# A change to a kernel

A Trainium2 kernel in raw Bass. Each change is traced through the code before it is run; then its result is given, and at the end why.

## The inputs

From the reference program:

~~~python
D_MODEL = 1024
BATCH = 1
SEQ = 512
DEPTH = 2
HEAD_DIM = 64
SB_HEADS = 8
SWA_HEADS = 8
SWA_KV_HEADS = 2
SWA_GROUP = SWA_HEADS // SWA_KV_HEADS
WINDOW = 128
BLOCK = 128
D_FF = 4 * D_MODEL
ROPE_THETA = 10000.0
EPS = 1e-6
NEG = -1e30
SB_W = SB_HEADS * HEAD_DIM
SWA_Q_W = SWA_HEADS * HEAD_DIM
SWA_KV_W = SWA_KV_HEADS * HEAD_DIM
MIX_W = SB_W + SWA_Q_W
IN_W = 3 * SB_W + SWA_Q_W + 2 * SWA_KV_W
kernel_name = "hybrid_stickbreak_swa_sink_block"
_drawn_inputs = setup_inputs
def setup_inputs(seed: int = 0) -> dict:
    key = jax.random.key(seed)
    ks = jax.random.split(key, 12)
    f32 = jnp.float32
    x = jax.random.normal(ks[0], (BATCH, SEQ, D_MODEL), f32)
    positions = jnp.arange(SEQ, dtype=jnp.int32)
    attn_norm = 1.0 + 0.02 * jax.random.normal(ks[1], (DEPTH, D_MODEL), f32)
    w_in = jax.random.normal(ks[2], (DEPTH, D_MODEL, IN_W), f32) * D_MODEL ** -0.5
    sb_norm = 1.0 + 0.02 * jax.random.normal(ks[3], (DEPTH, SB_W), f32)
    swa_norm = 1.0 + 0.02 * jax.random.normal(ks[4], (DEPTH, SWA_Q_W), f32)
    sinks = 0.5 * jax.random.normal(ks[5], (DEPTH, SWA_HEADS), f32)
    w_out = jax.random.normal(ks[6], (DEPTH, MIX_W, D_MODEL), f32) * MIX_W ** -0.5
    mlp_norm = 1.0 + 0.02 * jax.random.normal(ks[7], (DEPTH, D_MODEL), f32)
    w_up = jax.random.normal(ks[8], (DEPTH, D_MODEL, D_FF), f32) * D_MODEL ** -0.5
    w_down = jax.random.normal(ks[9], (DEPTH, D_FF, D_MODEL), f32) * D_FF ** -0.5
    final_norm = 1.0 + 0.02 * jax.random.normal(ks[10], (D_MODEL,), f32)
    return {"x": x, "positions": positions, "attn_norm": attn_norm, "w_in": w_in,
            "sb_norm": sb_norm, "swa_norm": swa_norm, "sinks": sinks, "w_out": w_out,
            "mlp_norm": mlp_norm, "w_up": w_up, "w_down": w_down, "final_norm": final_norm}
def setup_inputs(seed=0):
    import zlib
    import numpy as np
    out = dict(_drawn_inputs(seed))
    spreads = {}
    factors = {'sb_norm': 4.692,
     'swa_norm': 4.351,
     'sinks': 6.128,
     'mlp_norm': 2.934,
     'final_norm': 2.931}
    for name, (base, spread) in spreads.items():
        noise = np.random.default_rng([zlib.crc32(name.encode()), seed]).standard_normal(out[name].shape)
        drawn = base * np.exp(spread * noise) if base else spread * noise
        out[name] = jnp.asarray(drawn.astype(out[name].dtype))
    for name, factor in factors.items():
        out[name] = (out[name] * factor).astype(out[name].dtype)
    return out
~~~

## The kernel

This version passes the check below. Parts that the changes do not touch are left out, as marked.

~~~python
from contextlib import ExitStack
import numpy as np
import concourse.bass as bass
from concourse import mybir
F32 = mybir.dt.float32
F32R = mybir.dt.float32r
I32 = mybir.dt.int32
ALU = mybir.AluOpType
ACT = mybir.ActivationFunctionType
AX = mybir.AxisListType
P = 128
DM = 1024
T = 512
DEPTH = 2
DH = 64
SB_HEADS, SWA_HEADS, KV_HEADS = 8, 8, 2
SB_W, SWA_W = SB_HEADS * DH, SWA_HEADS * DH
PAIRS = SB_HEADS // 2
D_FF = 4 * DM
EPS = 1e-6
NEG = -1e30
THETA = 10000.0
KC = DM // P
NB = T // P
SCALE = DH ** -0.5
IN_TILES = 18
OUT_PACKS = KC // 2
QUARTERS = 4
SWA_OUT, SB_OUT = IN_TILES, IN_TILES + OUT_PACKS
MLP_AT = IN_TILES + 2 * OUT_PACKS
PACKS = MLP_AT + QUARTERS * 2 * KC
SPLIT_SLOTS = 4
RAW_SLOTS = 2
AHEAD = SPLIT_SLOTS - 1
GAINS = KC + KC + KC
SWA_TILE = IN_TILES
SB_TILE = SWA_TILE + KC
MLP_TILE = SB_TILE + KC
CLOSING = (KC - 2, KC - 1)
STORES = [[(0, c) for c in range(0, KC, 2)] + [(1, 0), (1, 4)], [(1, 2), (1, 6)]]
HALF = T // 2
DENSE = MLP_TILE + QUARTERS * 2 * KC
TILES_0 = [
    ("sbk", 0), ("sbq", 0), ("swq", 0), ("swq", 1), ("sbv", 0), ("swk", 0), ("swv", 0), ("sbq", 1),
    ("sbk", 1), ("swq", 2), ("swq", 3), ("sbv", 1), ("sbk", 2), ("sbq", 2), ("sbk", 3), ("sbv", 2),
    ("sbq", 3), ("sbv", 3),
]
TILES_1 = [
    ("sbq", 0), ("swq", 0), ("swk", 0), ("swq", 1), ("sbv", 0), ("sbk", 0), ("swv", 0), ("sbq", 1),
    ("sbk", 1), ("swq", 2), ("swq", 3), ("sbk", 2), ("sbv", 1), ("sbq", 2), ("sbk", 3), ("sbv", 2),
    ("sbv", 3), ("sbq", 3),
]
COLUMN_BLOCK = {"sbq": 0, "sbk": 4, "sbv": 8, "swq": 12, "swk": 16, "swv": 17}
Z_AT = {0: 0, 1: 512, 3: 896, 2: 1024}
Z_LEN = {j: T - P * j for j in range(NB)}
Z_ALL = sum(Z_LEN.values())
LAST_HEAD = SB_HEADS - 1
PIECE_BLOCKS = ((1, 2, 3), (0,))
PIECE_SUMS = [sorted(((j, jj) for j in blocks for jj in range(j, NB)), key=lambda pair: pair[1]) for blocks in PIECE_BLOCKS]
PIECE_LAST = (2, 0)
PIECE_COLUMNS = (slice(Z_AT[1], Z_ALL), slice(0, Z_AT[1]))
PIECES = 2 * SB_HEADS
# ... lines 63 to 105 left out
    def __init__(self, tiles, order):
        self.tiles = tiles
        self.tile_of = {kind: t for t, kind in enumerate(tiles)}
        self.steps = [(word.rstrip("0123456789"), int(word.lstrip("ABCDEFGHKLMNOPQRSTUVWX")))
                      for word in order.split()]
        self.w_use = self.numbered("WS", "WT", "NA", "NW", "NS")
        self.w_norm = {"attention": self.w_use["NA", 0], "swa": self.w_use["NW", 0], "sb": self.w_use["NS", 0],
                       "mlp": len(self.w_use)}
        self.o_use = self.numbered("BA", "WA")
        self.th_use, self.tl_use, self.vl_use = self.numbered("TH"), self.numbered("TL"), self.numbered("VL")
        self.vt_use, self.re_use = self.numbered("VT"), self.numbered("RE")
        self.scaled = self.numbered("TE", "RA")
    def numbered(self, *kinds):
        return {s: n for n, s in enumerate(x for x in self.steps if x[0] in kinds)}
PLANS = [Plan(TILES_0, ORDER_0), Plan(TILES_1, ORDER_1)]
W_USES = len(PLANS[0].w_use) + 1
O_USES = len(PLANS[0].o_use)
QK_TILES, V_TILES = len(PLANS[0].th_use), len(PLANS[0].vl_use)
ROPE_TILES = len(PLANS[0].re_use)
SCALES = len(PLANS[0].scaled)
SWA_STEPS = SWA_HEADS // 4 * NB
SWA_CHUNKS = SWA_HEADS // 2
NORMS = {"attention": 0, "swa": 1, "sb": 2, "mlp": 3}
assert all(p.w_norm["attention"] < p.w_norm["swa"] < p.w_norm["sb"] for p in PLANS)
CREDIT = SPLIT_SLOTS
SPLIT_AT = {0: (MLP_AT - 1, MLP_AT), 2: (MLP_AT + 1,), 4: (MLP_AT + 2,)}
ADDS = KC - 1
START, PASSES = 0, 2 * DEPTH
FULL_AT = [0] + [KC + ADDS * k for k in range(PASSES)]
ADDED_AT = [0, 0]
for k in range(1, PASSES):
    ADDED_AT.append(ADDED_AT[-1] + (ADDS if k % 2 else ADDS - 1))
TWO_PI = 2 * np.pi
ROUND = 1.5 * 2.0 ** 23
PI_BELOW = 3.1415925
def pieces(value, bits, n):
    out = []
    for _ in range(n):
        unit = 2.0 ** (np.floor(np.log2(abs(value))) - bits + 1)
        out.append(float(np.round(value / unit) * unit))
        value -= out[-1]
    return out
TWO_PI_PARTS = pieces(TWO_PI, 12, 3)
def slot_of(p):
    return p % SPLIT_SLOTS
def last_tile(p):
    if p < 0:
        return p
    if p < IN_TILES:
        return p
    if p < MLP_AT:
        return SWA_TILE + 2 * (p - SWA_OUT) + 1
    return MLP_TILE + p - MLP_AT
def free_after(p):
    return last_tile(p - SPLIT_SLOTS)
def build(nc, x_in, positions, weights, gains_in, sinks_in, inv_freq_in, out):
    with ExitStack() as ctx:
        def sb(name, shape, dtype=F32):
            return ctx.enter_context(nc.sbuf_tensor(name, shape, dtype))
        def sem(name):
            return ctx.enter_context(nc.semaphore(name))
        Z3 = ctx.enter_context(nc.psum_tensor("Z", [P, 3, T], F32))
        O = ctx.enter_context(nc.psum_tensor("O", [P, T], F32))
        DW = ctx.enter_context(nc.psum_tensor("DW", [P, 4, T], F32))
        D, W = DW[:, 0:2, :], DW[:, 2:4, :]
        z_main = Z3[:, :, :].rearrange("p a b -> p (a b)")[:, 0:Z_ALL]
        z_last = DW[:, 1:4, :].rearrange("p a b -> p (a b)")[:, 0:Z_ALL]
        Z = [z_last if n == LAST_HEAD else z_main for n in range(SB_HEADS)]
# ... lines 174 to 195 left out
        rms_a = sb("rms_a", [P, T])
# ... lines 197 to 229 left out
        def v_part(kind, j, f):
            heads = vsw[:, :, :, :] if kind == "swv" else vst[:, j % 2]
            return heads.rearrange("p j a d -> p (j a) d")[:, :, f * DH:(f + 1) * DH]
        def qk_part(kind, j, f):
            return {"swq": qsw[:, j % 2, f]}[kind]
        def head(a):
            return slice(a * DH, (a + 1) * DH)
        def gain_of(l, i):
            return gains[:, l * GAINS + i:l * GAINS + i + 1]
        work0, work1 = work[:, 0, 0:T], work[:, 0, T:2 * T]
        count, turns, theta = Z3[:, 0, :], cos[:, :], sin[:, :]
        sq_w = rms_w[:, :].rearrange("p (s i t) -> p s i t", s=2, i=2)
        scratch = {"swa": (flat_probs[:, 0:T], flat_probs[:, T:2 * T])}
        posi = work[:, 1, 2 * P:2 * P + T].bitcast(I32)
        first_half = [slice(0, KC // 2), slice(KC // 2, KC)]
        columns = [slice(h * HALF, (h + 1) * HALF) for h in range(2)]
        closing_bank = [[D[:, (MLP_TILE + KC + d + 1) % 2, 0:HALF] for d in CLOSING],
                        [Z3[:, i, 0:HALF] for i in range(2)]]
        raw_in = [sem(f"raw_in{i}") for i in range(RAW_SLOTS)]
        x_loaded = [sem(f"x_loaded{c}") for c in range(KC)]
        positions_loaded, sinks_loaded, gains_loaded, out_stored = map(sem, (
            "positions_loaded", "sinks_loaded", "gains_loaded", "out_stored"))
        raw_half, w_half_hi, w_half, gained = map(sem, ("raw_half", "w_half_hi", "w_half", "gained"))
        tile_done, half_done, vt_done, w_full, z_full, zx_full, o_full = map(sem, (
            "tile_done", "half_done", "vt_done", "w_full", "z_full", "zx_full", "o_full"))
        (w_hi, kf_hi, v_hi, sb_ln, sb_hi, z_drained, sb_ahi, swa_exp, pt_hi, o_moved, n_ln, n_exp, mw_hi, mb_hi, x_hi,
         sq_full, mlp_relu, mlp_hi, trig, kf_moved, swa_sq) = map(sem, (
             "w_hi", "kf_hi", "v_hi", "sb_ln", "sb_hi", "z_drained", "sb_ahi", "swa_exp", "pt_hi", "o_moved",
             "n_ln", "n_exp", "mw_hi", "mb_hi", "x_hi", "sq_full", "mlp_relu", "mlp_hi", "trig", "kf_moved", "swa_sq"))
        (d_drained, scaled, qk_ready, v_ready, w_drained, sb_sp, sb_split, swa_max, swa_rcp, pt_ready,
         o_drained, swa_o, sb_o, mw_norm, mw_ready, mb_ready, x_full, xa_ready, xm_ready, mlp_sq, u_ready, angle,
         start_summed, y_ready) = map(sem, (
             "d_drained", "scaled", "qk_ready", "v_ready", "w_drained", "sb_sp", "sb_split",
             "swa_max", "swa_rcp", "pt_ready", "o_drained", "swa_o", "sb_o", "mw_norm", "mw_ready", "mb_ready",
             "x_full", "xa_ready", "xm_ready", "mlp_sq", "u_ready", "angle",
             "start_summed", "y_ready"))
        (w_ready, sb_alo, masks, sq_added, start_added, swa_p, swa_summed, turned_sin) = map(sem, (
            "w_ready", "sb_alo", "masks", "sq_added", "start_added", "swa_p", "swa_summed", "turned_sin"))
        x_dram = x_in.rearrange("(c p) t -> p c t", p=P)
        out_dram = out.rearrange("(c p) t -> p c t", p=P)
        block = ctx.enter_context(nc.Block())
        @block.sync
        def _(sp_):
            sp_.dma_start(raw[:, 0, first_half[0]], weights[0][:, 0:KC // 2 * P]).then_inc(raw_half, 16)
            sp_.dma_start(x[:, 1], x_dram[:, 1]).then_inc(x_loaded[1], 16)
            sp_.dma_start(raw[:, 0, first_half[1]], weights[0][:, KC // 2 * P:]).then_inc(raw_in[0], 16)
            for c in range(3, KC):
                sp_.dma_start(x[:, c], x_dram[:, c]).then_inc(x_loaded[c], 16)
            sp_.dma_start(raw[:, 1], weights[1]).then_inc(raw_in[1], 16)
            sp_.dma_start(posi, positions.partition_broadcast(P)).then_inc(positions_loaded, 16)
            sp_.dma_start(inv_freq[:, :], inv_freq_in).then_inc(positions_loaded, 16)
            sp_.dma_start(sinks[:, :], sinks_in.partition_broadcast(P)).then_inc(sinks_loaded, 16)
            def load(at, n):
                sp_.wait_ge(w_ready, at + n + 1)
                sp_.dma_start(raw[:, n % RAW_SLOTS], weights[bass.ds(at + n + RAW_SLOTS, 1)].rearrange(
                    "a p k -> p (a k)")).then_inc(raw_in[n % RAW_SLOTS], 16)
            for n in range(AHEAD):
                sp_.wait_ge(w_ready, n + 1)
                sp_.dma_start(raw[:, n % RAW_SLOTS], weights[n + RAW_SLOTS]).then_inc(raw_in[n % RAW_SLOTS], 16)
            for l, plan in enumerate(PLANS):
                for step, n in plan.steps:
                    if step == "CL":
                        load(l * PACKS, n)
                last = l == DEPTH - 1
                with sp_.Fori(MLP_AT // 2 - 1, PACKS // 2 - 2 if last else (PACKS + AHEAD - 1) // 2) as i:
                    for n in (1, 2):
                        load(l * PACKS + i * RAW_SLOTS, n)
                if last:
                    load(l * PACKS, PACKS - AHEAD)
            for n in range(RAW_SLOTS):
                sp_.wait_ge(raw_in[n], PACKS // 2 * DEPTH * 16)
            for h, c in STORES[0]:
                sp_.wait_ge(y_ready, h * KC + c + 2)
                sp_.dma_start(out_dram[:, c:c + 2, columns[h]], x[:, c:c + 2, columns[h]]).then_inc(out_stored, 16)
            sp_.wait_ge(out_stored, 16 * KC)
        @block.tensor
        def _(pe):
            def products(slot, bank, rhs, chunks, at0, first, last, ready=None):
                for i, c in enumerate(chunks):
                    if ready is not None:
                        ready(c)
                    k, start, stop = at0 + i, first and i == 0, last and i == len(chunks) - 1
                    pe.matmul(bank, w[:, slot, 0, k], rhs[:, 0, c], start=start, stop=False)
                    pe.matmul(bank, w[:, slot, 0, k], rhs[:, 1, c], start=False, stop=False)
                    mm = pe.matmul(bank, w[:, slot, 1, k], rhs[:, 0, c], start=False, stop=stop)
                return mm
            def take(l, p, tile, q=0):
                pe.wait_ge(w_ready, l * PACKS + q * 2 * KC + p + 1)
                pe.wait_ge(d_drained, l * DENSE + q * 2 * KC + tile + 1)
            def add_norm(squares, start, stop):
                return pe.matmul(W[:, 0, :], minus_one[:, :].bitcast(F32), squares, start=start, stop=stop)
            def norm_sum(k):
                pe.wait_ge(sq_added, ADDED_AT[k] + ADDS - 1)
                add_norm(acc[:, 0, :], True, False)
                pe.wait_ge(sq_full, FULL_AT[k] + ADDS)
                add_norm(sq[1], False, True).then_inc(w_full, 1)
            pe.sem_inc(tile_done, CREDIT)
            for l, plan in enumerate(PLANS):
                for step, n in plan.steps:
                    if step == "T":
                        def ready(i):
                            pe.wait_ge(xa_ready, l * KC + i + 1)
                        if l == 0 and n == 0:
                            pe.wait_ge(w_half, 1)
                        else:
                            pe.wait_ge(w_ready, l * PACKS + n + 1)
                        if n < 2 or n > 5:
                            pe.wait_ge(d_drained, l * DENSE + n + 1)
# ... lines 338 to 340 left out
                    elif step == "U":
                        def ready(i):
                            pe.wait_ge(xa_ready, l * KC + i + 1)
                        if l == 0 and n == 0:
                            pe.wait_ge(w_ready, 1)
                        products(slot_of(l * PACKS + n), tile_bank[n], xa, range(KC // 2, KC), KC // 2, False, True,
                                 ready if n == 0 else None).then_inc(tile_done, 1)
                    elif step == "NP":
                        pe.wait_ge(masks, 5)
                        pe.wait_ge(w_drained, 1)
                        pe.wait_ge(start_added, 1)
# ... lines 352 to 361 left out
                    elif step == "NW":
                        pe.wait_ge(swa_summed, l * SWA_STEPS + SWA_STEPS)
                        pe.wait_ge(w_drained, l * W_USES + plan.w_norm["swa"] + 1)
                        add_norm(acc[:, 0, :], True, True).then_inc(w_full, 1)
# ... lines 366 to 390 left out
                    elif step == "WT":
                        b = n % NB
                        pe.wait_ge(swa_p, l * SWA_STEPS + n + 1)
                        pe.wait_ge(w_drained, l * W_USES + plan.w_use[step, n] + 1)
                        for kb in (0, 1) if b else (1,):
# ... lines 396 to 453 left out
                    elif step == "BA":
                        pe.wait_ge(sb_alo, l * PIECES + 2 * n + 2)
                        pe.wait_ge(o_drained, l * O_USES + plan.o_use[step, n] + 1)
                        if n % 2 == 0:
# ... lines 458 to 477 left out
                    def ready(i):
                        pe.wait_ge(mb_ready, l * PAIRS + i + 1)
# ... lines 480 to 487 left out
                        def ready(i):
                            pe.wait_ge(xm_ready, l * KC + i + 1)
# ... lines 490 to 498 left out
                        def ready(i):
                            pe.wait_ge(u_ready, l * QUARTERS * KC + q * KC + i + 1)
# ... lines 501 to 512 left out
            def closing_products(h, i):
                p = MLP_AT + KC + CLOSING[i]
                slot = slot_of((DEPTH - 1) * PACKS + p)
                if h == 0:
                    take(DEPTH - 1, p, MLP_TILE + KC + CLOSING[i], QUARTERS - 1)
                for k in range(KC):
                    for a, b in ((0, 0), (0, 1), (1, 0)):
                        mm = pe.matmul(closing_bank[h][i], w[:, slot, a, k], u[:, b, k, columns[h]],
                                       start=k == a == b == 0, stop=k == KC - 1 and a == 1)
                mm.then_inc(half_done, 1)
            def closing_norm(h):
                sums = W[:, h, columns[h]]
                pe.wait_ge(w_drained, DEPTH * W_USES + 1)
                pe.wait_ge(sq_added, ADDED_AT[PASSES] + ADDS - len(CLOSING))
                pe.matmul(sums, minus_one[:, :].bitcast(F32), acc[:, 0, columns[h]], start=True, stop=False)
                for i, d in enumerate(CLOSING):
                    pe.wait_ge(sq_full, FULL_AT[PASSES] + ADDS - len(CLOSING) + 2 * h + i + 1)
                    mm = pe.matmul(sums, minus_one[:, :].bitcast(F32), sq[d % 2][:, columns[h]], start=False, stop=i == 1)
                mm.then_inc(w_full, 1)
# ... lines 532 to 538 left out
        def _(act):
            def split(l, p, q=0):
                n = q * 2 * KC + p
                at_layer = p % PACKS
                free = free_after(at_layer) + (DENSE if p >= PACKS else q * 2 * KC)
                act.wait_ge(raw_in[p % 2], l * (PACKS // 2 * 16) + q * (KC * 16) + (p // 2 + 1) * 16)
                act.wait_ge(tile_done, l * DENSE + free + 1 + CREDIT)
                act.activation(w[:, slot_of(l * PACKS + p), 0], raw[:, p % 2], ACT.Identity).then_inc(w_hi, 1)
            def norm_exp(use, width, dst, sums=W[:, 0, :]):
                act.wait_ge(w_full, use + 1)
                act.activation(dst, sums, ACT.Ln, scale=-1.0 / width, bias=eps[:, :]).then_inc(n_ln, 1)
                act.drain()
                act.activation(dst, dst, ACT.Exp, scale=-0.5).then_inc(n_exp, 1)
            def chunk_hi(dst, count, c, gain):
                act.wait_ge(x_full, count + 1)
                act.activation(dst[:, 0, c], x[:, c], ACT.Identity, scale=gain).then_inc(x_hi, 1)
            def chunk_square(k, c):
                if c == 0:
                    act.activation(acc[:, 0], x[:, c], ACT.Square)
                else:
                    act.wait_ge(sq_added, ADDED_AT[k] + max(c - 2, 0))
                    act.activation(sq[c % 2], x[:, c], ACT.Square).then_inc(sq_full, 1)
# ... lines 561 to 563 left out
            def first_split(p):
                act.wait_ge(raw_in[p % 2], (p // 2 + 1) * 16)
                act.activation(w[:, slot_of(p), 0], raw[:, p % 2], ACT.Identity).then_inc(w_hi, 1)
            def half_split(h):
                at = first_half[h]
                act.activation(w[:, 0, 0, at], raw[:, 0, at], ACT.Identity).then_inc(w_half_hi if h == 0 else w_hi, 1)
            def first_square(c):
                act.activation(sq_start[c], x[:, c], ACT.Square).then_inc(sq_full, 1)
# ... lines 572 to 586 left out
            for l, plan in enumerate(PLANS):
                for step, n in plan.steps:
                    if step == "CH":
                        split(l, n)
                    elif step == "SN":
                        act.preload_act_table_set("trig_and_small")
                        act.wait_ge(angle, 1)
                        act.activation(sin[:, :], sin[:, :], ACT.Sin)
                        act.activation(cos[:, :], cos[:, :], ACT.Sin).then_inc(trig, 1)
                        act.preload_act_table_set("natural_log_exp_and_others")
                    elif step == "NAE":
# ... lines 598 to 622 left out
                    elif step == "RE":
                        act.wait_ge(scaled, l * SCALES + plan.scaled["TE", n] + 1)
                        for a in range(2):
                            last = act.activation(kf[head(1 - a), n % 2], tile_bank[n][head(a), :], ACT.Identity)
                        last.then_inc(kf_moved, 1)
                    elif step == "VH":
                        kind, j = plan.tiles[n]
                        act.wait_ge(vt_done, l * V_TILES + plan.vt_use["VT", n] + 1)
                        if kind == "sbv" and j >= 2:
                            act.wait_ge(o_full, l * O_USES + plan.o_use["BA", 2 * (j - 2) + 1] + 1)
                        act.activation(v_part(kind, j, 0), tile_bank[n].rearrange("p (m d) -> p m d", d=DH), ACT.Identity).then_inc(v_hi, 1)
                    elif step == "BE":
                        h, at_ = n // 2, PIECE_COLUMNS[n % 2]
                        part = work[:, h % 2, at_]
                        act.wait_ge(z_full, l * PIECES + n + 1)
                        if h > 1:
                            act.wait_ge(sb_alo, l * PIECES + n - 3)
                        act.activation(part, Z[h][:, at_], ACT.Abs)
                        act.drain()
# ... lines 642 to 644 left out
                    elif step == "BH":
                        h, at_ = n // 2, PIECE_COLUMNS[n % 2]
                        act.wait_ge(sb_sp, l * PIECES + n + 1)
                        if h:
                            act.wait_ge(zx_full, l * PIECES + 2 * h)
                        act.activation(sp[:, 0, at_], work[:, h % 2, at_], ACT.Identity).then_inc(sb_hi, 1)
                    elif step == "XE":
                        h, at_ = n // 2, PIECE_COLUMNS[n % 2]
                        act.wait_ge(zx_full, l * PIECES + n + 1)
                        act.activation(work[:, h % 2, at_], Z[h][:, at_], ACT.Exp).then_inc(z_drained, 1)
                    elif step == "XH":
                        h, at_ = n // 2, PIECE_COLUMNS[n % 2]
                        act.drain()
                        if h:
                            act.wait_ge(o_full, l * O_USES + plan.o_use["BA", h - 1] + 1)
                        act.activation(at[:, 0, at_], work[:, h % 2, at_], ACT.Identity).then_inc(sb_ahi, 1)
                    elif step == "BO":
                        act.wait_ge(o_full, l * O_USES + plan.o_use["BA", n] + 1)
                        a, b = n % 2 * DH, (1 - n % 2) * DH
                        act.activation(other[a:a + DH, :], O[b:b + DH, :], ACT.Identity).then_inc(o_moved, 1)
                    elif step == "GH":
                        act.wait_ge(sb_o, l * PAIRS + n + 1)
                        if n == 0:
                            act.wait_ge(tile_done, l * DENSE + IN_TILES + CREDIT)
                        act.activation(mix_sb[:, 0, n], o[:, n % 2], ACT.Identity,
                                       scale=gain_of(l, KC + n)).then_inc(mb_hi, 1)
                    elif step == "WE":
                        act.wait_ge(swa_max, l * SWA_STEPS + n + 1)
# ... lines 673 to 678 left out
                    elif step == "WH":
                        act.wait_ge(w_full, l * W_USES + plan.w_use["WT", n] + 1)
                        kb = 0 if n % NB else 1
                        if n:
                            act.wait_ge(o_full, l * O_USES + plan.o_use["WA", n - 1] + 1)
                        act.activation(pt[:, 0, kb:], W[:, kb:], ACT.Identity).then_inc(pt_hi, 1)
                    elif step == "WO":
                        act.wait_ge(o_full, l * O_USES + plan.o_use["WA", n] + 1)
                        act.activation(other[0:DH, 0:2 * P], O[DH:P, 0:2 * P], ACT.Identity)
                        act.activation(other[DH:P, 0:2 * P], O[0:DH, 2 * P:T], ACT.Identity).then_inc(o_moved, 1)
                    elif step == "SQ":
                        pair, b = divmod(n, NB)
                        act.wait_ge(swa_o, l * SWA_STEPS + n + 1)
                        if n > 1:
                            act.wait_ge(swa_summed, l * SWA_STEPS + n - 1)
                        act.activation(sq_w[:, n % 2], osw[:, 2 * pair:2 * pair + 2, b * P:(b + 1) * P], ACT.Square
                                       ).then_inc(swa_sq, 1)
                    elif step == "MH":
                        act.wait_ge(mw_norm, l * SWA_CHUNKS + n + 1)
                        act.activation(mix_swa[:, 0, n], osw[:, n], ACT.Identity,
                                       scale=gain_of(l, KC + PAIRS + n)).then_inc(mw_hi, 1)
                for d in range(KC):
                    for p in SPLIT_AT.get(d, ()):
# ... lines 702 to 704 left out
                def quarter(q, first, last):
                    for c in range(KC):
                        split(l, MLP_AT + c + AHEAD, q)
                        act.wait_ge(tile_done, l * DENSE + q * 2 * KC + MLP_TILE + c + 1 + CREDIT)
                        act.activation(relu[c % 2], D[:, (MLP_TILE + c + 1) % 2], ACT.Relu).then_inc(mlp_relu, 1)
                        act.wait_ge(mlp_sq, l * QUARTERS * KC + q * KC + c + 1)
                        act.activation(u[:, 0, c], kf[:, c % 2], ACT.Identity).then_inc(mlp_hi, 1)
                        if first and c == 3:
                            norm_exp(l * W_USES + plan.w_norm["mlp"], DM, work1)
                    for d in range(KC):
# ... lines 715 to 718 left out
                        if last:
# ... lines 720 to 723 left out
                                chunk_hi(xa, l * 2 * KC + KC + d, d, gain_of(l, GAINS + d))
                            chunk_square(2 * l + 2, d)
                            if l + 1 == DEPTH:
                                act.drain()
                                act.activation(x[:, d], x[:, d], ACT.Identity, scale=gain_of(DEPTH, d)).then_inc(gained, 1)
                            if l + 1 < DEPTH and d == KC - 1:
                                chunk_hi(xa, l * 2 * KC + KC + d, d, gain_of(l, GAINS + d))
                quarter(0, True, False)
                with act.Fori(1, QUARTERS - 1) as q:
                    quarter(q, False, False)
                quarter(QUARTERS - 1, False, True)
            def closing_square(h, i):
                d = CLOSING[i]
                act.wait_ge(x_full, DEPTH * 2 * KC - len(CLOSING) + 2 * h + i + 1)
                act.wait_ge(sq_added, ADDED_AT[PASSES] + d - 2)
                act.activation(sq[d % 2][:, columns[h]], x[:, d, columns[h]], ACT.Square).then_inc(sq_full, 1)
            def closing_exp(h):
                norm_exp(DEPTH * W_USES + h, DM, work1[:, columns[h]], W[:, h, columns[h]])
            closing_square(0, 0)
            closing_square(0, 1)
            closing_square(1, 0)
            closing_exp(0)
            closing_square(1, 1)
            closing_exp(1)
            for h, c in STORES[1]:
                act.wait_ge(y_ready, h * KC + c + 2)
                act.dma_start(out_dram[:, c:c + 2, columns[h]], x[:, c:c + 2, columns[h]]).then_inc(out_stored, 16)
        @block.gpsimd
        def _(pool):
            def split(l, p, q=0):
                pool.wait_ge(w_hi, l * PACKS + q * 2 * KC + p + 1)
                slot = slot_of(l * PACKS + p)
                pool.tensor_tensor(w[:, slot, 1], raw[:, p % 2], w[:, slot, 0].bitcast(F32), ALU.subtract
                                   ).then_inc(w_ready, 1)
            def add_squares(k, c):
                if c and (k % 2 or c < KC - 1) and (k < PASSES or c not in CLOSING):
                    pool.wait_ge(sq_full, FULL_AT[k] + c)
                    pool.tensor_tensor(acc[:, 0], acc[:, 0], sq[c % 2], ALU.add)
                    pool.drain().then_inc(sq_added, 1)
            def constant(dst, value, fill, compare, base, step, channel):
                pool.memset(dst, value)
                pool.drain()
                pool.affine_select(out=dst, in_=dst, compare_op=compare, fill=fill, base=base,
                                   pattern=[[step, dst.shape[1]]], channel_multiplier=channel)
                pool.drain()
# ... lines 769 to 775 left out
            pool.affine_select(out=window, in_=window, compare_op=ALU.is_gt, fill=NEG, base=0,
                               pattern=[[1, 2 * P]], channel_multiplier=-1)
            pool.drain().then_inc(masks, 1)
            for dst, src in ((ident_r, diag), (minus_tri, tri), (minus_one, row), (band, window)):
                pool.tensor_copy(dst[:, :], src).then_inc(masks, 1)
            pool.wait_ge(sq_full, 2)
            pool.wait_ge(w_ready, 2)
            pool.tensor_tensor(sq_start[0], sq_start[0], sq_start[1], ALU.add).then_inc(start_added, 1)
            split(0, 2)
            pool.memset(group_rows[:, :], 0.0)
# ... lines 786 to 789 left out
            for l, plan in enumerate(PLANS):
                for step, n in plan.steps:
                    if step == "CL":
                        split(l, n)
                    elif step == "XL":
                        h, at_ = n // 2, PIECE_COLUMNS[n % 2]
                        pool.wait_ge(sb_ahi, l * PIECES + n + 1)
                        pool.tensor_tensor(at[:, 1, at_], work[:, h % 2, at_], at[:, 0, at_].bitcast(F32), ALU.subtract
                                           ).then_inc(sb_alo, 1)
                    elif step == "RM":
                        pool.wait_ge(kf_moved, l * ROPE_TILES + plan.re_use["RE", n] + 1)
                        pool.wait_ge(trig, 1)
                        pool.tensor_tensor(kf[:, n % 2], kf[:, n % 2], sin[:, :], ALU.mult).then_inc(turned_sin, 1)
                    elif step == "WN":
                        at0 = 0 if n % NB else P
                        pool.wait_ge(swa_rcp, l * SWA_STEPS + n + 1)
                        pool.tensor_tensor(probs[:, :, at0:], probs[:, :, at0:],
                                           small[:, 4, :].unsqueeze(2).to_broadcast([P, 4, 2 * P - at0]),
                                           ALU.mult).then_inc(swa_p, 1)
                    elif step == "SA":
                        total = acc[:, 0, n % NB * P:(n % NB + 1) * P]
                        pool.wait_ge(swa_sq, l * SWA_STEPS + n + 1)
                        if n < NB:
                            pool.tensor_tensor(total, sq_w[:, n % 2, 0], sq_w[:, n % 2, 1], ALU.add)
                        else:
                            for i in range(2):
                                pool.tensor_tensor(total, total, sq_w[:, n % 2, i], ALU.add)
                                pool.drain()
                        pool.drain().then_inc(swa_summed, 1)
                for d in range(KC):
                    for p in SPLIT_AT.get(d, ()):
                        split(l, p)
                    add_squares(2 * l + 1, d)
                with pool.Fori(0, QUARTERS - 1) as q:
                    for p in range(MLP_AT + AHEAD, MLP_AT + AHEAD + 2 * KC):
                        split(l, p, q)
                for c in range(KC):
                    p = MLP_AT + c + AHEAD
                    split(l, p, QUARTERS - 1)
                for d in range(KC):
                    p = MLP_AT + KC + d + AHEAD
                    if d < KC - AHEAD:
                        split(l, p, QUARTERS - 1)
                    elif l + 1 < DEPTH:
                        split(l, PACKS + d - (KC - AHEAD))
                    add_squares(2 * l + 2, d)
        @block.vector
        def _(dve):
            def norm_mean(count, width, mean, sums=W[:, 0, :]):
                dve.wait_ge(n_ln, count + 1)
                dve.tensor_scalar(mean, sums, -1.0 / width, EPS, ALU.mult, ALU.add).then_inc(w_drained, 1)
            def norm_refine(count, mean, guess, dst):
                dve.drain()
                dve.wait_ge(n_exp, count + 1)
                dve.scalar_tensor_tensor(dst, mean, -0.5, guess, ALU.mult, ALU.mult)
                dve.drain()
                dve.tensor_tensor(dst, dst, guess, ALU.mult)
                dve.drain()
                dve.scalar_tensor_tensor(dst, dst, 1.5, guess, ALU.add, ALU.mult)
                dve.drain()
            def chunk_lo(dst, count, c, gain, ready):
                dve.wait_ge(x_hi, count + 1)
                dve.scalar_tensor_tensor(dst[:, 1, c], x[:, c], gain, dst[:, 0, c].bitcast(F32), ALU.mult,
                                         ALU.subtract).then_inc(ready, 1)
            def half_split(h):
                at = first_half[h]
                return dve.tensor_tensor(w[:, 0, 1, at], raw[:, 0, at], w[:, 0, 0, at].bitcast(F32), ALU.subtract)
            def first_split(p):
                dve.wait_ge(w_hi, p + 1)
                dve.tensor_tensor(w[:, slot_of(p), 1], raw[:, p % 2], w[:, slot_of(p), 0].bitcast(F32), ALU.subtract
                                  ).then_inc(w_ready, 1)
            dve.sem_inc(d_drained, 2)
            dve.sem_inc(w_drained, 1)
# ... lines 863 to 866 left out
            for c in range(KC):
                chunk_lo(xa, c, c, gains[:, c:c + 1], xa_ready)
                if c == 1:
                    dve.wait_ge(w_hi, 1)
                    half_split(1).then_inc(w_ready, 1)
            first_split(1)
            dve.wait_ge(positions_loaded, 32)
# ... lines 874 to 882 left out
            dve.tensor_scalar(neg_sink[:, :], sinks[:, :], -1.0, None, ALU.mult)
            dve.wait_ge(sq_full, 4)
            dve.tensor_tensor(sq_start[2], sq_start[2], sq_start[3], ALU.add).then_inc(start_summed, 1)
            for c in (4, 6):
                dve.wait_ge(sq_full, c + 2)
                dve.tensor_tensor(sq_start[c], sq_start[c], sq_start[c + 1], ALU.add)
            dve.drain()
            dve.tensor_tensor(sq_start[4], sq_start[4], sq_start[6], ALU.add).then_inc(start_summed, 1)
            for l, plan in enumerate(PLANS):
                for step, n in plan.steps:
# ... lines 893 to 924 left out
                    elif step == "TE":
# ... lines 926 to 928 left out
                        dve.scalar_tensor_tensor(dst, tile_bank[n], SCALE if kind in ("sbq", "swq") else 1.0, rms_a[:, :],
                                                 ALU.mult, ALU.mult).then_inc(scaled, 1)
                    elif step == "RS":
                        dve.wait_ge(kf_moved, l * ROPE_TILES + plan.re_use["RE", n] + 1)
                        dve.wait_ge(trig, 1)
                        dve.tensor_tensor(tile_bank[n], tile_bank[n], cos[:, :], ALU.mult)
                        dve.drain()
                    elif step == "RA":
                        dve.wait_ge(turned_sin, l * ROPE_TILES + plan.re_use["RE", n] + 1)
                        dve.tensor_tensor(tile_bank[n], tile_bank[n], kf[:, n % 2], ALU.add).then_inc(scaled, 1)
                    elif step == "TL":
                        kind, j = plan.tiles[n]
# ... lines 941 to 966 left out
                    elif step == "BP":
                        h, at_ = n // 2, PIECE_COLUMNS[n % 2]
                        dve.wait_ge(sb_ln, l * PIECES + n + 1)
                        dve.scalar_tensor_tensor(work[:, h % 2, at_], Z[h][:, at_], 0.0, work[:, h % 2, at_], ALU.max,
                                                 ALU.add).then_inc(sb_sp, 1)
                    elif step == "BL":
                        h, at_ = n // 2, PIECE_COLUMNS[n % 2]
# ... lines 974 to 990 left out
                    elif step == "GL":
                        dve.wait_ge(mb_hi, l * PAIRS + n + 1)
                        dve.scalar_tensor_tensor(mix_sb[:, 1, n], o[:, n % 2], gain_of(l, KC + n),
                                                 mix_sb[:, 0, n].bitcast(F32), ALU.mult, ALU.subtract
# ... lines 995 to 1028 left out
                    elif step == "MN":
                        dve.tensor_tensor(osw[:, n], osw[:, n], rms_w[:, :], ALU.mult).then_inc(mw_norm, 1)
                    elif step == "ML":
                        dve.wait_ge(mw_hi, l * SWA_CHUNKS + n + 1)
                        dve.scalar_tensor_tensor(mix_swa[:, 1, n], osw[:, n], gain_of(l, KC + PAIRS + n),
                                                 mix_swa[:, 0, n].bitcast(F32), ALU.mult, ALU.subtract
                                                 ).then_inc(mw_ready, 1)
                    elif step == "OE":
                        tile = SWA_TILE + n
                        dve.wait_ge(tile_done, l * DENSE + tile + 1 + CREDIT)
                        dve.tensor_tensor(x[:, n], swa_bank[n % len(swa_bank)], x[:, n], ALU.add).then_inc(d_drained, 1)
                for d in range(KC):
                    tile = SB_TILE + d
# ... lines 1042 to 1044 left out
                    dve.drain()
                    dve.tensor_tensor(x[:, d], bank, x[:, d], ALU.add).then_inc(d_drained, 1)
                    dve.drain().then_inc(x_full, 1)
                    if d:
# ... lines 1049 to 1051 left out
                def quarter(q, first, last):
                    for c in range(KC):
                        count = l * QUARTERS * KC + q * KC + c
                        dve.wait_ge(mlp_relu, count + 1)
                        dve.tensor_tensor(kf[:, c % 2], relu[c % 2], relu[c % 2], ALU.mult).then_inc(mlp_sq, 1)
                        dve.sem_inc(d_drained, 1)
                        dve.wait_ge(mlp_hi, count + 1)
                        dve.tensor_tensor(u[:, 1, c], kf[:, c % 2], u[:, 0, c].bitcast(F32), ALU.subtract
                                          ).then_inc(u_ready, 1)
# ... lines 1061 to 1066 left out
                    for d in range(KC):
# ... lines 1068 to 1072 left out
                        dve.drain()
                        dve.tensor_tensor(x[:, d], D[:, (tile + 1) % 2], x[:, d], ALU.add).then_inc(d_drained, 1)
                        if last:
                            dve.drain().then_inc(x_full, 1)
                            if l + 1 < DEPTH:
                                chunk_lo(xa, l * 2 * KC + 2 * KC + d, d, gain_of(l, GAINS + d), xa_ready)
                        else:
                            dve.drain()
                quarter(0, True, False)
                with dve.Fori(1, QUARTERS - 1) as q:
                    quarter(q, False, False)
                quarter(QUARTERS - 1, False, True)
            def closing_add(h, i):
                bank, chunk = closing_bank[h][i], x[:, CLOSING[i], columns[h]]
                dve.wait_ge(half_done, 2 * h + i + 1)
                dve.tensor_tensor(bank, bank, rms2[:, columns[h]], ALU.mult)
                dve.drain()
                dve.tensor_tensor(chunk, bank, chunk, ALU.add)
                dve.drain().then_inc(x_full, 1)
            def closing_mean(h):
                norm_mean(DEPTH * len(NORMS) + h, DM, work0[:, columns[h]], W[:, h, columns[h]])
            def closing_refine(h):
                norm_refine(DEPTH * len(NORMS) + h, work0[:, columns[h]], work1[:, columns[h]], rms_a[:, columns[h]])
            def closing_scale(h, c):
                rms = rms_a[:, columns[h]]
                if c in CLOSING:
                    dve.scalar_tensor_tensor(x[:, c, columns[h]], x[:, c, columns[h]], gain_of(DEPTH, c), rms,
                                             ALU.mult, ALU.mult).then_inc(y_ready, 1)
                else:
                    both = x[:, c:c + 2, columns[h]]
                    dve.tensor_tensor(both, both, rms.unsqueeze(1).to_broadcast([P, 2, HALF]), ALU.mult).then_inc(y_ready, 2)
            closing_add(0, 0)
            closing_add(0, 1)
            closing_add(1, 0)
            closing_mean(0)
            closing_refine(0)
            closing_add(1, 1)
            dve.wait_ge(gained, KC - len(CLOSING))
            closing_scale(0, 0)
            closing_scale(0, 2)
            closing_mean(1)
            closing_scale(0, 4)
            closing_refine(1)
            closing_scale(0, KC - 2)
            closing_scale(0, KC - 1)
            for c in (0, 2, 4, KC - 2, KC - 1):
                closing_scale(1, c)
def kernel(**inputs):
    import concourse.bacc as bacc
    from concourse.bass_utils import run_bass_kernel_spmd
    a = {k: np.ascontiguousarray(v) for k, v in inputs.items()}
    group = SWA_HEADS // KV_HEADS
    pairs = [h for e in range(PAIRS) for h in (e, group + e)]
    swa_rows = np.concatenate([np.arange(h * DH, (h + 1) * DH) for h in pairs])
    in_columns = np.arange(a["w_in"].shape[2])
    turn = np.arange(P).reshape(2, 2, DH // 2).transpose(1, 0, 2).reshape(-1)
    in_columns[3 * SB_W:3 * SB_W + SWA_W] = 3 * SB_W + swa_rows.reshape(PAIRS, P)[:, turn].reshape(-1)
    in_columns[3 * SB_W + SWA_W:3 * SB_W + SWA_W + P] = 3 * SB_W + SWA_W + turn
    def pack(part):
        return part.reshape(KC, P, P).transpose(1, 0, 2)
    order, gains, sinks = [], [], []
    for l in range(DEPTH):
        w_in, w_out, w_up, w_down = a["w_in"][l][:, in_columns], a["w_out"][l], a["w_up"][l], a["w_down"][l]
        for kind, j in PLANS[l].tiles:
            m = COLUMN_BLOCK[kind] + j
            order.append(pack(w_in[:, m * P:(m + 1) * P]))
        for rows in (SB_W + swa_rows, np.arange(SB_W)):
            for k in range(OUT_PACKS):
                order.append(pack(np.concatenate([w_out[rows, d * P:(d + 1) * P] for d in (2 * k, 2 * k + 1)])))
        for q in range(QUARTERS):
            for c in range(KC):
                order.append(pack(w_up[:, (q * KC + c) * P:(q * KC + c + 1) * P]))
            for d in range(KC):
                order.append(pack(w_down[q * DM:(q + 1) * DM, d * P:(d + 1) * P]))
        gains += [a["attn_norm"][l], a["sb_norm"][l], a["swa_norm"][l][swa_rows], a["mlp_norm"][l]]
        sinks += [a["sinks"][l][[g * group + 2 * t + i for t in range(group // 2) for g in range(KV_HEADS)
                                 for i in range(2)]]]
    weights = np.stack(order).reshape(PACKS * DEPTH, P, KC * P)
    gains = np.concatenate(gains + [a["final_norm"]]).reshape(-1, P).T
    half = DH // 2
    inv_freq = np.tile((1.0 / (THETA ** (np.arange(half) * (2.0 / DH)))).astype(np.float32), P // half)[:, None]
    inv_freq[:DH] *= -1
    arrays = {
        "in_x": a["x"][0].T, "in_positions": a["positions"][None, :], "in_weights": weights, "in_gains": gains,
        "in_sinks": np.concatenate(sinks)[None, :], "in_inv_freq": inv_freq,
    }
    arrays = {k: np.ascontiguousarray(v) for k, v in arrays.items()}
    nc = bacc.Bacc("TRN2", target_bir_lowering=False, num_devices=1, dynamic_dma_scratch_size=512)
    args = [nc.dram_tensor(k, v.shape, mybir.dt.from_np(v.dtype), kind="ExternalInput").ap() for k, v in arrays.items()]
    args.append(nc.dram_tensor("out_x", (DM, T), F32, kind="ExternalOutput").ap())
    build(nc, *args)
    r = run_bass_kernel_spmd(nc, [arrays], core_ids=[0])
    return np.ascontiguousarray(r.results[0]["out_x"].T)[None]
~~~

## The check

Each version is built for the chip and then run in the instruction-level simulator with its race detector on. The run must end, and the outputs must be finite and agree with the reference within bounds. A version can fail by a data race, a semaphore race, a deadlock, NaN or inf, wrong values, a read of memory that it has not written, or a refusal by the build. The simulator fills memory that was never written with NaN and refuses most reads of bytes that still belong to an earlier tile. The race detector takes semaphore waits and drains, with what follows from them, as order. Queue order serves between TensorE's matmuls and transposes, except in the row-tile case below; on another engine it does not order a compute instruction's write after an earlier compute instruction's read, whatever the distance. It also counts as data races, when nothing orders them, two engines on one PSUM bank and 32-partition quadrant, reads included; two matmuls from different row tiles of one tiling mode into one bank and quadrant; and two Pool instructions in which different Q7 cores both read or both write the same 16 partitions, the cores being counted from each operand's start partition. A wait on an engine's compute instruction covers its earlier compute instructions. Most reads of SBUF or PSUM bytes last written under another tensor's name are refused, padding included.

## Change 1, to the kernel above

~~~diff
--- before.py
+++ after.py
@@ -37,6 +37,7 @@
 SB_TILE = SWA_TILE + KC
 MLP_TILE = SB_TILE + KC
 CLOSING = (KC - 2, KC - 1)
+VECTOR_SCALES, GPSIMD_SCALES = [[0, 2], list(range(0, KC, 2))], [4, 6]
 STORES = [[(0, c) for c in range(0, KC, 2)] + [(1, 0), (1, 4)], [(1, 2), (1, 6)]]
 HALF = T // 2
 DENSE = MLP_TILE + QUARTERS * 2 * KC
@@ -258,16 +259,27 @@
              "n_ln", "n_exp", "mw_hi", "mb_hi", "x_hi", "sq_full", "mlp_relu", "mlp_hi", "trig", "kf_moved", "swa_sq"))
         (d_drained, scaled, qk_ready, v_ready, w_drained, sb_sp, sb_split, swa_max, swa_rcp, pt_ready,
          o_drained, swa_o, sb_o, mw_norm, mw_ready, mb_ready, x_full, xa_ready, xm_ready, mlp_sq, u_ready, angle,
-         start_summed, y_ready) = map(sem, (
+         start_summed, y_vector, closing_rms) = map(sem, (
              "d_drained", "scaled", "qk_ready", "v_ready", "w_drained", "sb_sp", "sb_split",
              "swa_max", "swa_rcp", "pt_ready", "o_drained", "swa_o", "sb_o", "mw_norm", "mw_ready", "mb_ready",
              "x_full", "xa_ready", "xm_ready", "mlp_sq", "u_ready", "angle",
-             "start_summed", "y_ready"))
-        (w_ready, sb_alo, masks, sq_added, start_added, swa_p, swa_summed, turned_sin) = map(sem, (
-            "w_ready", "sb_alo", "masks", "sq_added", "start_added", "swa_p", "swa_summed", "turned_sin"))
+             "start_summed", "y_vector", "closing_rms"))
+        (w_ready, sb_alo, masks, sq_added, start_added, swa_p, swa_summed, turned_sin, y_gpsimd) = map(sem, (
+            "w_ready", "sb_alo", "masks", "sq_added", "start_added", "swa_p", "swa_summed", "turned_sin", "y_gpsimd"))
         x_dram = x_in.rearrange("(c p) t -> p c t", p=P)
         out_dram = out.rearrange("(c p) t -> p c t", p=P)
         block = ctx.enter_context(nc.Block())
+        rms_o = [O[:, columns[h]] for h in range(2)]
+        def both_by_rms(h, c, rms):
+            both = x[:, c:c + 2, columns[h]]
+            return both, both, rms.unsqueeze(1).to_broadcast([P, 2, HALF]), ALU.mult
+        def gains_applied(h, c):
+            return KC + 2 * h if c in CLOSING else KC - len(CLOSING)
+        def wait_scaled(engine, h, c):
+            if c in VECTOR_SCALES[h]:
+                engine.wait_ge(y_vector, h * len(VECTOR_SCALES[0]) + VECTOR_SCALES[h].index(c) + 1)
+            else:
+                engine.wait_ge(y_gpsimd, GPSIMD_SCALES.index(c) + 1)
         @block.sync
         def _(sp_):
             sp_.dma_start(raw[:, 0, first_half[0]], weights[0][:, 0:KC // 2 * P]).then_inc(raw_half, 16)
@@ -299,7 +311,7 @@
             for n in range(RAW_SLOTS):
                 sp_.wait_ge(raw_in[n], PACKS // 2 * DEPTH * 16)
             for h, c in STORES[0]:
-                sp_.wait_ge(y_ready, h * KC + c + 2)
+                wait_scaled(sp_, h, c)
                 sp_.dma_start(out_dram[:, c:c + 2, columns[h]], x[:, c:c + 2, columns[h]]).then_inc(out_stored, 16)
             sp_.wait_ge(out_stored, 16 * KC)
         @block.tensor
@@ -739,14 +751,22 @@
                 act.activation(sq[d % 2][:, columns[h]], x[:, d, columns[h]], ACT.Square).then_inc(sq_full, 1)
             def closing_exp(h):
                 norm_exp(DEPTH * W_USES + h, DM, work1[:, columns[h]], W[:, h, columns[h]])
+            def closing_gain(h, i):
+                d = CLOSING[i]
+                act.activation(x[:, d, columns[h]], x[:, d, columns[h]], ACT.Identity, scale=gain_of(DEPTH, d)).then_inc(gained, 1)
             closing_square(0, 0)
             closing_square(0, 1)
             closing_square(1, 0)
             closing_exp(0)
+            closing_gain(0, 0)
+            closing_gain(0, 1)
+            closing_gain(1, 0)
             closing_square(1, 1)
+            act.drain()
+            closing_gain(1, 1)
             closing_exp(1)
             for h, c in STORES[1]:
-                act.wait_ge(y_ready, h * KC + c + 2)
+                wait_scaled(act, h, c)
                 act.dma_start(out_dram[:, c:c + 2, columns[h]], x[:, c:c + 2, columns[h]]).then_inc(out_stored, 16)
         @block.gpsimd
         def _(pool):
@@ -833,6 +853,10 @@
                     elif l + 1 < DEPTH:
                         split(l, PACKS + d - (KC - AHEAD))
                     add_squares(2 * l + 2, d)
+            pool.wait_ge(closing_rms, 1)
+            for c in GPSIMD_SCALES:
+                pool.wait_ge(gained, gains_applied(0, c))
+                pool.tensor_tensor(*both_by_rms(0, c, rms_a[:, columns[0]])).then_inc(y_gpsimd, 1)
         @block.vector
         def _(dve):
             def norm_mean(count, width, mean, sums=W[:, 0, :]):
@@ -1090,32 +1114,33 @@
                 dve.tensor_tensor(chunk, bank, chunk, ALU.add)
                 dve.drain().then_inc(x_full, 1)
             def closing_mean(h):
-                norm_mean(DEPTH * len(NORMS) + h, DM, work0[:, columns[h]], W[:, h, columns[h]])
+                norm_mean(DEPTH * len(NORMS) + h, DM, rms_o[h], W[:, h, columns[h]])
             def closing_refine(h):
-                norm_refine(DEPTH * len(NORMS) + h, work0[:, columns[h]], work1[:, columns[h]], rms_a[:, columns[h]])
+                guess = work1[:, columns[h]]
+                dve.drain()
+                dve.wait_ge(n_exp, DEPTH * len(NORMS) + h + 1)
+                dve.scalar_tensor_tensor(rms_o[h], rms_o[h], -0.5, guess, ALU.mult, ALU.mult)
+                dve.drain()
+                dve.tensor_tensor(rms_o[h], rms_o[h], guess, ALU.mult)
+                dve.drain()
+                if h == 0:
+                    dve.scalar_tensor_tensor(rms_a[:, columns[h]], rms_o[h], 1.5, guess, ALU.add, ALU.mult).then_inc(closing_rms, 1)
+                dve.scalar_tensor_tensor(rms_o[h], rms_o[h], 1.5, guess, ALU.add, ALU.mult)
+                dve.drain()
             def closing_scale(h, c):
-                rms = rms_a[:, columns[h]]
-                if c in CLOSING:
-                    dve.scalar_tensor_tensor(x[:, c, columns[h]], x[:, c, columns[h]], gain_of(DEPTH, c), rms,
-                                             ALU.mult, ALU.mult).then_inc(y_ready, 1)
-                else:
-                    both = x[:, c:c + 2, columns[h]]
-                    dve.tensor_tensor(both, both, rms.unsqueeze(1).to_broadcast([P, 2, HALF]), ALU.mult).then_inc(y_ready, 2)
+                dve.wait_ge(gained, gains_applied(h, c))
+                dve.tensor_tensor(*both_by_rms(h, c, rms_o[h])).then_inc(y_vector, 1)
             closing_add(0, 0)
             closing_add(0, 1)
             closing_add(1, 0)
             closing_mean(0)
             closing_refine(0)
             closing_add(1, 1)
-            dve.wait_ge(gained, KC - len(CLOSING))
             closing_scale(0, 0)
             closing_scale(0, 2)
             closing_mean(1)
-            closing_scale(0, 4)
             closing_refine(1)
-            closing_scale(0, KC - 2)
-            closing_scale(0, KC - 1)
-            for c in (0, 2, 4, KC - 2, KC - 1):
+            for c in VECTOR_SCALES[1]:
                 closing_scale(1, c)
 def kernel(**inputs):
     import concourse.bacc as bacc
~~~

### Trace

1. Hunks in order.
- Constants: `VECTOR_SCALES = [[0, 2], [0, 2, 4, 6]]`, `GPSIMD_SCALES = [4, 6]`.
- Semaphores: `y_ready` is replaced by `y_vector` and `y_gpsimd`; `closing_rms` is added.
- Helpers: `rms_o[h] = O[:, columns[h]]` (PSUM bank O, fp32, [128, 256]), `both_by_rms`, `gains_applied`, `wait_scaled`.
- SP stores wait through `wait_scaled`.
- ACT: `closing_gain` scales `x[:, 6 or 7, columns[h]]` in place and increments `gained`; one drain; ACT stores use `wait_scaled`.
- Pool: waits on `closing_rms` and `gained`, scales x chunks 4-5 and 6-7 of half 0 by `rms_a`.
- DVE: mean and refine move to `rms_o`; an extra write of `rms_a` for h = 0; `closing_scale` rewritten.

2. Counts of `gained`. Does the quarter loop give 6 or 8? Partly left out: quarter. The passing code waits `gained >= KC - len(CLOSING)` = 6 and applies the gain to chunks 6 and 7 itself, and `closing_add` lifts `x_full` from `32 - 2` = 30. So the last layer's loop handles d = 0..5 and gives 6. ACT then adds gain(0,0) = 7, gain(0,1) = 8, gain(1,0) = 9, gain(1,1) = 10. `gains_applied(0, 6)` = 8 and `gains_applied(1, 6)` = 10; other c give 6. All increments come from ACT, and the numbers match the chunks each scale needs.

3. Store waits. `y_vector`: (0,0) = 1, (0,2) = 2, (1,0) = 3, (1,2) = 4, (1,4) = 5, (1,6) = 6. `wait_scaled` for h = 1 gives 2 + index + 1 = 3, 4, 5, 6. `y_gpsimd`: (0,4) = 1, (0,6) = 2. SP stores (0,0), (0,2), (0,4), (0,6), (1,0), (1,4) wait 1, 2 on `y_vector`, 1, 2 on `y_gpsimd`, then 3, 5 on `y_vector`. ACT stores (1,2), (1,6) wait 4 and 6. Eight stores give 128 = `16 * KC`. `y_vector` and `y_gpsimd` each have a single incrementing engine.

4. ACT neighbours. Is `closing_gain(0, 0)`, which writes x[:, 6, half 0], ordered after the Square that reads it? Between them stands `closing_exp(0)`, whose `norm_exp` holds `act.drain()` after the Ln. That drain covers squares (0,0), (0,1) and (1,0), so gains (0,0), (0,1) and (1,0) are ordered. Gain (1,1) follows square (1,1) behind the new `act.drain()`. The DVE writes of those chunks are covered by the `x_full` waits 31, 32, 33, 34 in `closing_square`.

5. Deadlock. DVE `closing_add(1, 1)` gives `x_full` = 34 with no wait on `gained`. Scales (0,0) and (0,2) wait only for 6. `closing_mean(1)` waits on `n_ln`, which needs `w_full` from PE's `closing_norm(1)`, which needs `sq_full` from square (1,1), which needs `x_full` = 34. Pool waits on `closing_rms` (refine(0)) and `gained` = 8, both reached without Pool. No cycle forms.

6. Bank O. Does another engine touch O while DVE writes `rms_o`? The users on other engines are PE's attention matmuls and ACT's "BO" and "WO" reads. `norm_mean` waits `n_ln >= 9` for h = 0. That ACT Ln follows all earlier ACT instructions and waited on `w_full` from PE's closing norm, and a wait on an engine's compute instruction covers its earlier compute instructions. DVE's own earlier O accesses lie behind many `dve.drain()` calls. From then on only DVE uses O. The write is fp32, a 4-byte dtype, which the Trainium skill's page "PSUM — Partial Sum Buffer" requires of VectorE writes, and `closing_mean(h)` writes the half under the name O before any read.

7. Operands. The same page allows one PSUM tensor input per VectorE instruction. `tensor_scalar` reads W only; the refine steps read `rms_o` (PSUM) and `guess` (SBUF); the scale reads x (SBUF) and `rms_o`. Pool reads x and `rms_a`, both SBUF, all operands starting at partition 0, so each core keeps its own 16 partitions. Every operand is legal.

8. Pool accesses. `rms_a[:, half 0]` is written by the instruction that increments `closing_rms`, and Pool waits for 1. `rms_a` half 0 is not rewritten later. Chunks 4-5 were last written by ACT gains (6), chunks 6-7 by gains 7 and 8. `gained >= 8` also covers ACT's squares and, through them, DVE's `closing_add`. Pool's two instructions write disjoint chunks, and DVE scales chunks 0-3 of half 0 and columns 256-511 elsewhere.

9. Tail of `closing_refine(0)`. The lines are:
`dve.scalar_tensor_tensor(rms_a[:, columns[h]], rms_o[h], 1.5, guess, ...).then_inc(closing_rms, 1)`
`dve.scalar_tensor_tensor(rms_o[h], rms_o[h], 1.5, guess, ...)`
The first reads O columns 0-255. The second writes O columns 0-255. Is the write ordered after that read? The preceding `dve.drain()` stands before both, and the next one stands after both. No drain lies between them, and DVE never waits on `closing_rms`; only Pool does. The check's rule is that queue order on an engine other than TensorE does not order a write after an earlier read, whatever the distance. The two accesses are therefore an unordered read and write of the same PSUM bytes. The pair is emitted unconditionally for h = 0, so it exists on every schedule. For h = 1 the extra instruction is absent and the drain precedes the final write.

10. Remaining DVE neighbours. `closing_scale(0, 0)` reads `rms_o[0]` after refine's final drain. `closing_mean(1)` writes O columns 256-511 right after scale (0,2) reads columns 0-255: disjoint bytes on one engine. Refine(1) opens with a drain. Scale (1,6) writes x[:, 6:8, half 1], last written on DVE by `closing_add`, which ends in a drain, then by ACT, covered by `gained >= 10`. The removed `dve.wait_ge(gained, 6)` reappears inside every `closing_scale`.

11. Values. Squares are taken before the gains, so the norm uses ungained x. Each chunk of each half receives one gain and one rms factor: half 0 by DVE (0-3) and Pool (4-7), half 1 by DVE. `rms_a` gets (rms_o + 1.5) times guess from the value before the final in-place step, the same formula as `norm_refine`. In program order the numbers agree.

12. Weighing. Counts, operands, deadlock and values close. The one open fault is step 9: the in-place write of `rms_o[0]` directly after the `rms_a` instruction reads it, on DVE, with neither drain nor semaphore wait between. It is present on every schedule and lies before any store. The forecast is that the race detector reports a data race on bank O in `closing_refine(0)`.

Verdict before the run: it fails with a data race (chance of passing: 7 in 100).

### Result

The version passed the check. It also gave the right result on a Trainium2 chip.

## Why change 1 passed

A near version failed with a data race:

~~~text
PsumBankConflict: PSUM bank conflict (core 0): DVE READ(O) and the earlier Activation READ(O) both use PSUM bank 3, partitions 0-31, and nothing orders them: the earlier instruction is Activation instruction #873 and engine DVE is only synchronized with Activation instructions through #869.
Prior Instruction I-7313 : ACT Activation wait:S[closing_rms]>=1 out=[dt.float32@rms_a_set:[[512, 128], [1, 256]]] in=[dt.float32@O_set:[[512, 128], [1, 256]], 0, 1, 0] func=ActivationFunctionType.Identity  update:S[rms_moved]++1
[cut]
~~~

From that version to this one (the hunks that bear on the fault; 3 others are left out):

~~~diff
--- before.py
+++ after.py
@@ -755,7 +755,4 @@
                 d = CLOSING[i]
                 act.activation(x[:, d, columns[h]], x[:, d, columns[h]], ACT.Identity, scale=gain_of(DEPTH, d)).then_inc(gained, 1)
-            def rms_copy(h):
-                act.wait_ge(closing_rms, h + 1)
-                act.activation(rms_a[:, columns[h]], rms_o[h], ACT.Identity).then_inc(rms_moved, 1)
             closing_square(0, 0)
             closing_square(0, 1)
@@ -765,10 +762,8 @@
             closing_gain(0, 1)
             closing_gain(1, 0)
-            rms_copy(0)
             closing_square(1, 1)
             act.drain()
             closing_gain(1, 1)
             closing_exp(1)
-            rms_copy(1)
             for h, c in STORES[1]:
                 wait_scaled(act, h, c)
@@ -859,9 +854,8 @@
                         split(l, PACKS + d - (KC - AHEAD))
                     add_squares(2 * l + 2, d)
-            for h in range(2):
-                pool.wait_ge(rms_moved, h + 1)
-                for c in GPSIMD_SCALES[h]:
-                    pool.wait_ge(gained, gains_applied(h, c))
-                    pool.tensor_tensor(*both_by_rms(h, c, rms_a[:, columns[h]])).then_inc(y_gpsimd, 1)
+            pool.wait_ge(closing_rms, 1)
+            for c in GPSIMD_SCALES:
+                pool.wait_ge(gained, gains_applied(0, c))
+                pool.tensor_tensor(*both_by_rms(0, c, rms_a[:, columns[0]])).then_inc(y_gpsimd, 1)
         @block.vector
         def _(dve):
@@ -1123,6 +1117,15 @@
                 norm_mean(DEPTH * len(NORMS) + h, DM, rms_o[h], W[:, h, columns[h]])
             def closing_refine(h):
-                norm_refine(DEPTH * len(NORMS) + h, rms_o[h], work1[:, columns[h]], rms_o[h])
-                dve.sem_inc(closing_rms, 1)
+                guess = work1[:, columns[h]]
+                dve.drain()
+                dve.wait_ge(n_exp, DEPTH * len(NORMS) + h + 1)
+                dve.scalar_tensor_tensor(rms_o[h], rms_o[h], -0.5, guess, ALU.mult, ALU.mult)
+                dve.drain()
+                dve.tensor_tensor(rms_o[h], rms_o[h], guess, ALU.mult)
+                dve.drain()
+                if h == 0:
+                    dve.scalar_tensor_tensor(rms_a[:, columns[h]], rms_o[h], 1.5, guess, ALU.add, ALU.mult).then_inc(closing_rms, 1)
+                dve.scalar_tensor_tensor(rms_o[h], rms_o[h], 1.5, guess, ALU.add, ALU.mult)
+                dve.drain()
             def closing_scale(h, c):
                 dve.wait_ge(gained, gains_applied(h, c))
~~~

The exposed place is bank O. `rms_o[h] = O[:, columns[h]]` holds the closing rms in PSUM, and Pool needs an SBUF copy. Here DVE makes that copy itself, `dve.scalar_tensor_tensor(rms_a[:, columns[h]], rms_o[h], 1.5, guess, ...).then_inc(closing_rms, 1)`, and Pool waits on `closing_rms`. From `closing_mean(0)` on, only DVE touches O.

In the near version ACT made the copy in `rms_copy(0)`. That is I-7313: it waits on `closing_rms>=1`, reads O and writes 256 columns of `rms_a`. DVE never waited on `rms_moved`. The DVE reader is likely `closing_scale(0, 0)`, whose `gained >= 6` was met long before. The ids fit this: #869 is likely the Exp behind `n_exp`, and three `closing_gain` calls follow before #873.

The deciding rule is in the message, and the Trainium skill's page "PSUM — Partial Sum Buffer" agrees: two engines on one bank and quadrant collide, reads included.

The undrained in-place write of `rms_o[0]` after DVE's own read was not reported. The check's wording predicts a report, so wording and result disagree here. A likely reason lies in the second instruction, which itself reads the bytes that it overwrites. No run isolates that reason. The chip run gave the right result, which does not prove the order in general.

The trace in hindsight. The wrong forecast started from step 9: "The two accesses are therefore an unordered read and write of the same PSUM bytes." Step 12 then took it as the one open fault and forecast a data race from it. The lines were read correctly: no drain separates the pair, and the passing version contains it. The assumption was that the check reports every such pair, including a DVE instruction whose output `rms_o[h]` is also its first input.

The printed code cannot refute that outright. The Trainium skill's page "VectorE: DVE Perf Modes" reports the measured same-engine hazard as read-after-write and reports none for write-after-read, but it measured the chip and does not say what the check reports. The step did not weigh this.

Step 6 had already closed the real risk with "From then on only DVE uses O", yet step 12 gave it little weight. The counts recount correctly: `gained` 6 to 10, `y_vector` 1 to 6, `n_ln >= 9` and 128 for `out_stored`.

To carry over. When a change parks a value in a PSUM bank, list every engine that touches that bank, readers included, and find a wait between each pair. An in-place DVE update directly after a DVE read of the same PSUM bytes passed here without a drain, so such a pair alone is a doubt and not a certain race.
